# A change to a kernel

A Trainium2 kernel in raw Bass. Each change is traced through the code before it is run; then its result is given, and at the end why.

## The inputs

From the reference program:

~~~python
D_MODEL = 1024
BATCH = 1
SEQ = 256
DEPTH = 2
NSA_HEADS = 8
NSA_KV_GROUPS = 2
NSA_HPG = NSA_HEADS // NSA_KV_GROUPS
NSA_HEAD_DIM = 64
CMP_LEN = 32
CMP_STRIDE = 16
SLC_BLOCK = 64
N_SELECT = 16
WINDOW = 512
Q_BLOCK = 128
FORCE_SCORE = 1.0e4
RET_HEADS = 8
RET_QK_DIM = 64
RET_V_DIM = 128
RET_CHUNK = 128
ROPE_BASE = 10000.0
REL_BUCKETS = 32
REL_MAX_EXACT = 16
REL_MAX_DIST = 2048
N_EXPERTS = 16
N_GROUPS = 4
EXPERTS_PER_GROUP = N_EXPERTS // N_GROUPS
TOP_K = 2
D_EXPERT = 512
MOE_BLOCK = 128
DN_ALPHA = (2 * DEPTH) ** 0.25
DN_BETA = (8 * DEPTH) ** -0.25
LN_EPS = 1e-5
GN_EPS = 1e-5
NEG_INF = -1e30
W_NSA_Q = NSA_HEADS * NSA_HEAD_DIM
W_NSA_KV = NSA_KV_GROUPS * NSA_HEAD_DIM
W_NSA_GATE = NSA_HEADS * 3
W_RET_QK = RET_HEADS * RET_QK_DIM
W_RET_V = RET_HEADS * RET_V_DIM
IN_WIDTHS = (W_NSA_Q, W_NSA_KV, W_NSA_KV, W_NSA_KV, W_NSA_KV, W_NSA_KV, W_NSA_KV, W_NSA_GATE,
             W_RET_QK, W_RET_QK, W_RET_V, W_RET_V, D_MODEL, D_MODEL)
def setup_inputs(seed: int = 0) -> dict:
    key = jax.random.key(seed)
    ks = jax.random.split(key, 18)
    def nrm(k, shape, scale):
        return jax.random.normal(k, shape, jnp.float32) * scale
    return {
        'x': nrm(ks[0], (BATCH, SEQ, D_MODEL), 1.0),
        'w_in': nrm(ks[1], (DEPTH, D_MODEL, D_IN), D_MODEL ** -0.5),
        'cmp_pos': nrm(ks[2], (DEPTH, 2, CMP_LEN, NSA_HEAD_DIM), 0.1),
        'cmp_w1': nrm(ks[3], (DEPTH, 2, CMP_LEN * NSA_HEAD_DIM, NSA_HEAD_DIM), (CMP_LEN * NSA_HEAD_DIM) ** -0.5),
        'cmp_w2': nrm(ks[4], (DEPTH, 2, NSA_HEAD_DIM, NSA_HEAD_DIM), NSA_HEAD_DIM ** -0.5),
        'w_br_a': nrm(ks[5], (DEPTH, W_NSA_Q, D_MODEL), W_NSA_Q ** -0.5),
        'w_br_b': nrm(ks[6], (DEPTH, W_RET_V, D_MODEL), W_RET_V ** -0.5),
        'w_o': nrm(ks[7], (DEPTH, D_MODEL, D_MODEL), D_MODEL ** -0.5 * DN_BETA),
        'ln1_g': 1.0 + nrm(ks[8], (DEPTH, D_MODEL), 0.02),
        'ln1_b': nrm(ks[9], (DEPTH, D_MODEL), 0.02),
        'w_router': nrm(ks[10], (D_MODEL, N_EXPERTS), D_MODEL ** -0.5),
        'router_bias': nrm(ks[11], (N_EXPERTS,), 0.01),
        'moe_w_gate': nrm(ks[12], (DEPTH, N_EXPERTS, D_MODEL, D_EXPERT), D_MODEL ** -0.5),
        'moe_w_up': nrm(ks[13], (DEPTH, N_EXPERTS, D_MODEL, D_EXPERT), D_MODEL ** -0.5),
        'moe_w_down': nrm(ks[14], (DEPTH, N_EXPERTS, D_EXPERT, D_MODEL), D_EXPERT ** -0.5 * DN_BETA),
        'ln2_g': 1.0 + nrm(ks[15], (DEPTH, D_MODEL), 0.02),
        'ln2_b': nrm(ks[16], (DEPTH, D_MODEL), 0.02),
        'rel_bias': nrm(ks[17], (REL_BUCKETS, NSA_HEADS), 0.2),
    }
def setup_inputs(seed=0):
    import zlib
    import numpy as np
    out = dict(_drawn_inputs(seed))
    spreads = {}
    factors = {'rel_bias': 3.436}
    for name, (base, spread) in spreads.items():
        noise = np.random.default_rng([zlib.crc32(name.encode()), seed]).standard_normal(out[name].shape)
        drawn = base * np.exp(spread * noise) if base else spread * noise
        out[name] = __import__('jax').numpy.asarray(drawn.astype(out[name].dtype))
    for name, factor in factors.items():
        out[name] = (out[name] * factor).astype(out[name].dtype)
    return out
~~~

## The kernel

This version passes the check below. Parts that the changes do not touch are left out, as marked.

~~~python
import concourse.bass as bass
# ... lines 2 to 7 stand in the diff
P = 128
D = 1024
SEQ = 256
DEPTH = 2
NT = SEQ // P
KD = D // P
NH = 8
HD = 64
GROUPS = 2
# ... lines 17 to 19 left out
CP = 16
L2 = NLEN // 2
NE = 16
EG = 4
FE = 512
# ... lines 25 to 28 left out
SLOT = KD * 512
RING = 6
O_Q, O_KC, O_KW = 0, 512, 1024
O_QR, O_KR, O_VR, O_GR, O_MA, O_MB = 1304, 1816, 2328, 3352, 4376, 5400
ROW = 6424
CHUNKS = [("in", O_Q, 512), ("in", O_KC, 512), ("in", O_KW, 280), ("in", O_QR, 512), ("in", O_KR, 512),
          ("in", O_VR, 512), ("in", O_VR + 512, 512), ("in", O_GR, 512), ("in", O_GR + 512, 512),
          ("in", O_MA, 512), ("in", O_MA + 512, 512), ("br_a", 0, 1024),
# ... lines 37 to 43 stand in the diff
STEPS += [("q", 0), ("q", 1), ("kcvc",), ("ksvs",), ("kwvw",), ("gate",), ("win",), ("S", 0), ("qr", 0), ("N", 0), ("H",),
          ("qr", 1), ("KC",), ("VC",), ("CS",), ("S", 1), ("CN",), ("rot", 0), ("kr", 0), ("rot", 1), ("N", 1), ("CT",)]
_side = [("kr", 1)] + [("vr", c, t) for c in range(2) for t in range(NT)] \
    + [("gr", c, t) for c in range(2) for t in range(NT)]
# ... lines 48 to 57 left out
STEPS += [("ybT", t, c) for t in range(NT) for c in range(2)]
STEPS += [("wb", i) for i in range(4)]
for _t in range(NT):
    STEPS += [("wo", c, _t) for c in range(2)] + [("LN1", _t)]
# ... lines 62 to 67 stand in the diff
PJ = [s for s in STEPS if s[0] in ("q", "kcvc", "ksvs", "kwvw", "gate", "qr", "kr", "vr", "gr", "ma", "mb", "H", "KC")]
TP, SC, PV = [], [], []
for _s in STEPS:
    if _s[0] in ("xT", "CT", "ybT", "x1T"):
# ... lines 72 to 78 left out
    if _s[0] == "Y" or (_s[0] == "V" and _s[1] % 2):
        PV.append(_s)
PJ_AT = {s: i for i, s in enumerate(PJ)}
# ... lines 82 to 87 stand in the diff
FWD, FWD0, REV = 528, 272, 384
class Signal:
    def __init__(self, sem, per_layer, credit=0):
        self.sem, self.per_layer, self.credit = sem, per_layer, credit
    def at(self, l, n):
        return l * self.per_layer + n + self.credit
    def after(self, n):
        return n + self.credit
def build(nc, t):
# ... lines 97 to 114 stand in the diff
        gateb = vr[:].rearrange("p t d -> p (t d)").rearrange("p (b s) -> p b s", s=SEQ)
# ... lines 116 to 123 stand in the diff
        const = sb("const", NCONST)
        wrt = sb("wrt", KD, NE)
        bcmp = sb("bcmp", NT, NH, CP)
        scmp = sb("scmp", NT * NH, CP)
# ... lines 128 to 139 left out
        win = yflat[:, 1024:1024 + 2 * L2 * 30].rearrange("p (v l g c) -> p v l g c", v=2, l=L2, g=GROUPS)
        ybf = yb[:].rearrange("p t d -> p (t d)")
        rraw = ybf[:, 0:1024].rearrange("p (u b s) -> p u b s", u=2, b=2)
        rtmp = ybf[:, 1024:1536].rearrange("p (b s) -> p b s", b=2)
# ... lines 144 to 149 stand in the diff
        xg = yflat[:, 0:D].rearrange("p (k s) -> p k s", s=P)
        vflat = vr[:].rearrange("p t d -> p (t d)")
        ysb = vflat[:, 0:D]
        disp = vflat[:, D:D + 256].rearrange("p (t e s) -> p t e s", t=NT, e=2)
# ... lines 154 to 162 left out
        t["s_rb"] = sb("router_bias_rows", NE)[:]
# ... lines 164 to 166 left out
        at = [0]
# ... lines 168 to 177 left out
        rt = sb("rt", 12, NT, NE)
        npf = sb("passes_float", 4)
        pj = [bank(f"pj{i}") for i in range(2)]
# ... lines 181 to 190 stand in the diff
        pj_ready, pj_done = sem("pj_ready", len(PJ)), sem("pj_done", len(PJ))
        tp_ready, tp_done = sem("tp_ready", len(TP)), sem("tp_done", len(TP))
        sc_ready, sc_done = sem("sc_ready", len(SC)), sem("sc_done", len(SC))
        pv_ready, pv_done = sem("pv_ready", len(PV)), sem("pv_done", len(PV))
# ... lines 195 to 199 left out
        g_ready, u_ready, silu_done, h_ready = sem("g_ready"), sem("u_ready"), sem("silu_done"), sem("h_ready")
        dt_ready, dt_done = sem("dt_ready", 0, 1), sem("dt_done", 0, 1)
        ht_ready, ht_done = sem("ht_ready"), sem("ht_done", 0, 1)
        y_ready, y_done = sem("y_ready"), sem("y_done", 0, 2)
# ... lines 204 to 207 left out
        PITCH = REV + P
        SHIFTED = PITCH * P + P
        shift_dram = nc.dram_tensor("bias_shifted", [NH, SHIFTED], F32)
# ... lines 211 to 213 left out
        def chunk_source(l, n):
            kind, o, width = CHUNKS[n]
            if kind == "in":
                return w_in(l, o, width), KD * width
            if kind == "br_a":
# ... lines 219 to 231 stand in the diff
            else:
                eng.wait_ge(sc_ready.sem, sc_ready.at(l, SC_AT[LAST[n]] + 1))
        block = ctx.enter_context(nc.Block())
# ... lines 235 to 248 stand in the diff
                for i, freed in enumerate((g_ready, u_ready, y_ready)):
                    sp.wait_ge(freed.sem, freed.after(before * (2 if i == 2 else 1)))
                    sp.sem_inc(sp_paced.sem, 1)
                    for u in range(2):
                        load_expert(l, i, pair * 2 + u, u)
# ... lines 254 to 264 stand in the diff
                            sp.dma_start(x[:, tile, :], t["x"][0, tile * P:(tile + 1) * P, :]).then_inc(x_in.sem, 16)
                    src, floats = chunk_source(l, n)
# ... lines 267 to 273 stand in the diff
                sp.wait_ge(passes_ready.sem, passes_ready.at(l, 1))
                passes = sp.value_load(passes_sb[0:1, 0:1], min_val=1, max_val=SEQ // SLOTS)
                with sp.If(passes > 1):
                    with sp.Fori(1, passes) as r:
                        with sp.Fori(0, PAIRS) as pair:
                            load_pair(l, pair, sp.snap(pairs_before + r * PAIRS + pair))
                pairs_before = sp.snap(pairs_before + passes * PAIRS)
            for tile in range(NT):
                sp.wait_ge(x_ready.sem, x_ready.at(DEPTH - 1, 3 + tile))
                sp.dma_start(t["out"][0, tile * P:(tile + 1) * P, :], x[:, tile, :]).then_inc(out_done.sem, 16)
            sp.wait_ge(out_done.sem, 32)
        @block.gpsimd
        def _(pool):
            def zero_halves(l, buf, n):
# ... lines 288 to 293 stand in the diff
            pool.wait_ge(zero_once.sem, 1)
            for j in range(4):
                pool.dma_start(t["s_rel4"][32 * j:32 * j + 32, NH * j:NH * j + NH], t["rel_bias"]).then_inc(rel_in.sem, 16)
            pool.wait_ge(zero_once.sem, 3)
            for l in range(DEPTH):
                if l == 0:
                    zero_halves(l, qz, 0)
                    pool.wait_ge(setup_rows.sem, 1)
                    pool.dma_start(rows_dram[:, :], t["s_rows"]).then_inc(rows_out.sem, 16)
                    zero_halves(l, qrz, 2)
                    pool.wait_ge(rows_out.sem, 16)
# ... lines 305 to 311 stand in the diff
                for v in range(2):
                    pool.dma_start(cmpw[:, v], t["cmp_w1"][l, v].rearrange("(l q) m -> q l m", q=P)).then_inc(cw_in.sem, 16)
# ... lines 314 to 327 stand in the diff
        @block.tensor
        def _(pe):
            mm = pe.matmul
            pe.sem_inc(xg_ready.sem, xg_ready.credit)
            pe.sem_inc(dt_ready.sem, dt_ready.credit)
# ... lines 333 to 351 stand in the diff
                mm(sc[0][0:NH, 0:REV], t["s_rel4"][0:32, 0:NH], t["s_rev"], start=True, stop=True).then_inc(setup_mm.sem, 1)
                for qt in range(NT):
                    for c in range(0, CP, 4):
# ... lines 355 to 357 left out
                ins.then_inc(setup_mm.sem, 1)
            pairs_before = gathers_before = 0
            for l in range(DEPTH):
                for step in STEPS:
                    kind = step[0]
                    if kind in ("xT", "x1T", "ybT"):
                        _, tile, c = step
# ... lines 365 to 374 left out
                        src = yb if kind == "ybT" else x
# ... lines 376 to 381 left out
                    elif kind in ("q", "qr", "kr", "ma", "mb"):
                        i = step[1]
                        chunk = CHUNK_OF[kind] if kind in CHUNK_OF else (9 if kind == "ma" else 12) + i // 2
                        first = i % 2 == 0
# ... lines 386 to 405 stand in the diff
                        b = take(pj, pj_done, PJ_AT, l, step)
                        rows(0, b[:, 0:NG3], 2, 2 * P, NG3)
                        rows(1, b[:, NG3:2 * NG3], 2, 2 * P, NG3).then_inc(pj_ready.sem, 1)
                    elif kind in ("vr", "gr"):
                        _, c, tile = step
                        chunk = (5 if kind == "vr" else 7) + c
# ... lines 412 to 414 left out
                        rows(tile, b[:], chunk, 0, 512).then_inc(pj_ready.sem, 1)
# ... lines 416 to 454 left out
                    elif kind == "rot":
                        i = step[1]
                        src = ("qr", "kr")[i // 2], i % 2
# ... lines 458 to 508 left out
                    elif kind == "Y":
                        h = step[1]
                        if h == 0:
                            pe.wait_ge(pj_done.sem, pj_done.at(l, PJ_AT[("vr", 1, 1)] + 1))
                        pe.wait_ge(sc_done.sem, sc_done.at(l, SC_AT[("ST", h)] + 1))
                        b = take(pv, pv_done, PV_AT, l, step)
                        s = st[:, h % 2, :]
                        v = [vr[:, j, h * P:(h + 1) * P] for j in range(NT)]
                        mm(b[:, 0:P], s[:, 0:P], v[0], start=True, stop=True)
                        mm(b[:, P:SEQ], s[:, P:SEQ], v[0], start=True, stop=False)
                        mm(b[:, P:SEQ], s[:, SEQ:SEQ + P], v[1], start=False, stop=True).then_inc(pv_ready.sem, 1)
# ... lines 520 to 554 stand in the diff
                                     start=(k == 0), stop=(k == KD - 1))
                        ins.then_inc(sc_ready.sem, 1)
                    elif kind == "K":
# ... lines 558 to 564 left out
                        mm(b[:, 2 * NE:3 * NE], ones, oh[:, 1, :], start=False, stop=True).then_inc(sc_ready.sem, 1)
# ... lines 566 to 580 left out
                with pe.Fori(0, passes) as r:
# ... lines 582 to 586 left out
                    with pe.Fori(0, PAIRS) as pair:
# ... lines 588 to 594 left out
                        pe.wait_ge(xg_done.sem, xg_done.after(xn * 2 + 2))
                        for i, ready in enumerate((g_ready, u_ready)):
                            pe.wait_ge(landed_e[2 * i].sem, landed_e[2 * i].after(g * 32 + 32))
                            pe.wait_ge(landed_e[2 * i + 1].sem, landed_e[2 * i + 1].after(g * 32 + 32))
                            pe.wait_ge(acc_done.sem, acc_done.after(g * 4 - 3 + i))
                            pe.sem_inc(pe_paced.sem, 1)
# ... lines 601 to 607 stand in the diff
                        pe.wait_ge(h_ready.sem, h_ready.after(g + 1))
                        pe.wait_ge(ht_done.sem, ht_done.after(g))
# ... lines 610 to 613 left out
                        pe.wait_ge(acc_done.sem, acc_done.after(g * 4))
                        gather(1, pe.snap(xn + 1))
                        pe.wait_ge(ht_done.sem, ht_done.after(g + 1))
                        pe.wait_ge(landed_e[4].sem, landed_e[4].after(g * 32 + 32))
                        pe.wait_ge(landed_e[5].sem, landed_e[5].after(g * 32 + 32))
                        for half in range(2):
                            pe.wait_ge(y_done.sem, y_done.after(g * 2 - 1 + half))
                            pe.sem_inc(pe_paced.sem, 1)
# ... lines 622 to 628 stand in the diff
                            pe.wait_ge(y_done.sem, y_done.after(g * 2 + 1 + half))
                            if half == 1:
                                pe.wait_ge(xg_done.sem, xg_done.after(xn * 2 + 4))
# ... lines 632 to 635 left out
                pairs_before = pe.snap(pairs_before + passes * PAIRS)
                gathers_before = pe.snap(gathers_before + passes * (PAIRS + 1))
        @block.scalar
        def _(act):
            A = act.activation
# ... lines 641 to 646 left out
            act.dma_start(t["s_neg"], t["c_neg"]).then_inc(setup_in.sem, 16)
            pairs_before = gathers_before = 0
            for l in range(DEPTH):
                for step in STEPS:
                    kind = step[0]
                    if step in PJ_AT:
# ... lines 653 to 671 left out
                        elif kind == "kcvc":
                            for g in range(GROUPS):
                                src = pair[64 * g:64 * g + 64]
# ... lines 675 to 699 left out
                        elif kind == "mb":
                            ins = A(gateb[:, 2 * step[1]:2 * step[1] + 2, :], pair, ACT.Sigmoid)
                        ins.then_inc(pj_done.sem, 1)
# ... lines 703 to 714 stand in the diff
                        A(pcT[:], tp[i % 2][:, 0:SEQ], ACT.Copy).then_inc(tp_done.sem, 1)
                    elif kind == "T":
                        for half, (o, n) in enumerate(((0, 512), (512, 256))):
                            i = TP_AT[step + (half,)]
                            act.wait_ge(tp_ready.sem, tp_ready.at(l, i + 1))
                            A(pT[:, o:o + n], tp[i % 2][:, 0:n], ACT.Copy).then_inc(tp_done.sem, 1)
# ... lines 721 to 726 left out
                        act.wait_ge(soft_in.sem, soft_in.at(l, SOFT_AT[("S", h)] + 1))
# ... lines 728 to 771 left out
                pairs_before = act.snap(pairs_before + passes * PAIRS)
# ... lines 773 to 777 left out
        def _(dve):
# ... lines 779 to 798 left out
            def route(l, b):
# ... lines 800 to 846 left out
                TT(both, o1, o2, ALU.add).then_inc(oh_ready.sem, 1)
                v.wait_ge(oh_ready.sem, oh_ready.at(l, 1))
                then(TT(tmp, both, pr, ALU.mult))
# ... lines 850 to 862 stand in the diff
                    kind = step[0]
                    if step in SC_AT:
# ... lines 865 to 871 stand in the diff
                            for g in range(GROUPS):
                                src = bass.AP(kv2.tensor, kv2[:, a, g, 0:1].offset,
# ... lines 874 to 877 left out
                    elif kind == "VC":
                        blk = const[:, C_BLK:C_BLK + NH].rearrange("p (h d) -> p h d", d=1).broadcast_to([P, NH, HD])
                        v.tensor_tensor(vcz[:], b[:, 0:HD].rearrange("p (h d) -> p h d", h=1).broadcast_to([P, NH, HD]), blk,
                                        ALU.mult).then_inc(sc_done.sem, 1)
# ... lines 882 to 888 left out
                    elif kind == "CN":
# ... lines 890 to 895 left out
                        v.wait_ge(pj_done.sem, pj_done.at(l, PJ_AT[("gate",)] + 1))
                        then(v.tensor_tensor(crec.rearrange("p (t h) -> p t h", t=NT), crec.rearrange("p (t h) -> p t h", t=NT),
                                             gates[:, :, 0:NG3:3], ALU.mult))
                        v.tensor_tensor(scmp[:], scmp[:], crec.rearrange("p (n c) -> p n c", c=1).broadcast_to([P, NT * NH, CP]),
                                        ALU.mult).then_inc(p_ready.sem, 1)
# ... lines 901 to 908 stand in the diff
                            o = qt * SEQ
                            v.wait_ge(sc_ready.sem, sc_ready.at(l, i + 1))
                            v.tensor_tensor(s[:, o:o + 2 * n].rearrange("p (r k) -> p r k", r=2),
                                            sc[i % 2][:, 0:2 * n].rearrange("p (r k) -> p r k", r=2),
                                            bias[:, h:h + 1, SEQ - n:SEQ].broadcast_to([P, 2, n]), ALU.add).then_inc(sc_done.sem, 1)
                        v.wait_ge(sc_done.sem, sc_done.at(l, i))
                        v.tensor_reduce(nmax[:, 0:2], s[:, 0:SEQ].rearrange("p (r k) -> p r k", r=2), AX.X, ALU.max, negate=True)
                        v.wait_ge(sc_done.sem, sc_done.at(l, i + 1))
# ... lines 917 to 934 left out
                    elif kind == "rot":
                        r = step[1]
                        half = [P, 2, SEQ]
# ... lines 938 to 941 left out
                        if r < 2:
                            v.wait_ge(zeroed.sem, zeroed.at(l, 4))
                            v.tensor_tensor(qrz[0:64, 4 * r:4 * r + 4:2, :], rtmp[0:64], rsum[0:64], ALU.add)
                            v.tensor_tensor(qrz[64:P, 4 * r + 1:4 * r + 4:2, :], rtmp[64:P], rsum[64:P], ALU.add)\
                                .then_inc(sc_done.sem, 1)
                        else:
                            v.tensor_tensor(krT[:, 2 * (r - 2):2 * (r - 2) + 2, :], rtmp, rsum, ALU.add).then_inc(sc_done.sem, 1)
                        v.wait_ge(sc_done.sem, sc_done.at(l, i + 1))
                    elif kind == "ST":
# ... lines 951 to 958 stand in the diff
                    elif kind == "Y":
                        h = step[1]
                        i = PV_AT[step]
                        v.wait_ge(pv_ready.sem, pv_ready.at(l, i + 1))
                        v.tensor_copy(yraw[:, :, h * P:(h + 1) * P], pv[i % 2][:, 0:SEQ].rearrange("p (t d) -> p t d", t=NT))\
                            .then_inc(pv_done.sem, 1)
                        v.wait_ge(pv_done.sem, pv_done.at(l, i + 1))
# ... lines 966 to 984 left out
                        v.wait_ge(pj_done.sem, pj_done.at(l, PJ_AT[("gr", 1, 1)] + 1))
# ... lines 986 to 993 left out
                            v.wait_ge(pj_done.sem, pj_done.at(l, PJ_AT[("ma", j)] + 1))
                            v.tensor_tensor(m, product, m, ALU.mult).then_inc(sc_done.sem, 1)
                        else:
                            v.wait_ge(pj_done.sem, pj_done.at(l, PJ_AT[("mb", j)] + 1))
# ... lines 998 to 1000 left out
                    elif kind == "wo":
                        _, c, tile = step
# ... lines 1003 to 1006 left out
                        v.wait_ge(sc_done.sem, sc_done.at(l, SC_AT[("wo", 1, step[1])] + 1))
# ... lines 1008 to 1071 left out
                pairs_before = v.snap(pairs_before + passes * PAIRS)
# ... lines 1073 to 1077 left out
def _constants():
# ... lines 1079 to 1113 left out
    decay = np.where(diff[:, None, :] >= 0, np.exp(np.maximum(diff, 0)[:, None, :] * lg[None, :, None]), 0.0) * HD ** -0.5
    neg = np.where(np.arange(REV) > SEQ - 1, MASKED, 0.0)
    return {
        "c_pack": pack, "c_decay": decay.astype(f), "c_neg": np.tile(neg, (NH, 1)).astype(f),
# ... lines 1118 to 1140 left out
~~~

## The check

Each version is built for the chip and then run in the instruction-level simulator with its race detector on. The run must end, and the outputs must be finite and agree with the reference within bounds. A version can fail by a data race, a semaphore race, a deadlock, NaN or inf, wrong values, a read of memory that it has not written, or a refusal by the build. The simulator fills memory that was never written with NaN and refuses most reads of bytes that still belong to an earlier tile.

## Change 1, to the kernel above

~~~diff
--- before.py
+++ after.py
@@ -2,6 +2,7 @@
 from concourse import mybir
 from contextlib import ExitStack
 F32 = mybir.dt.float32
+F32R = mybir.dt.float32r
 ALU = mybir.AluOpType
 ACT = mybir.ActivationFunctionType
 AX = mybir.AxisListType
@@ -37,7 +38,8 @@
           ("in", O_MB, 512), ("in", O_MB + 512, 512), ("br_b", 0, 512), ("br_b", 512, 512),
           ("o", 0, 512), ("o", 512, 512)]
 NCH = len(CHUNKS)
-USES = NCH // RING
+MRAW = 4
+EXPERT_SLOT = (2, 3, 0, 1, 4, 5)
 SLOTS = 64
 PAIRS = NE // 2
 STEPS = [("xT", t, c) for t in range(NT) for c in range(2)]
@@ -62,6 +64,16 @@
 for _t in range(NT):
     STEPS += [("x1T", _t, c) for c in range(2)] + [("R", _t)]
 STEPS += [("route",), ("K",)]
+LAST = {0: ("q", 1), 1: ("ksvs",), 2: ("gate",), 3: ("qr", 1), 4: ("kr", 1), 5: ("vr", 0, 1), 6: ("vr", 1, 1),
+        7: ("gr", 0, 1), 8: ("gr", 1, 1), 9: ("ma", 1), 10: ("ma", 3), 11: ("wa", 3), 12: ("mb", 1),
+        13: ("mb", 3), 14: ("wb", 1), 15: ("wb", 3), 16: ("wo", 0, 1), 17: ("wo", 1, 1)}
+STEPS.insert(2, ("split", 0))
+STEPS.insert(5, ("split", 1))
+for _n in range(2, NCH):
+    STEPS.insert(STEPS.index(LAST[_n - 2]) + 1, ("split", _n))
+STEPS.insert(STEPS.index(("V", NH - 1)) + 1, ("yaS",))
+for _j in range(4):
+    STEPS.insert(STEPS.index(("wb", min(_j + 1, 3))) + 1 + (_j == 3), ("mS", _j))
 SOFT_AT = {s: i for i, s in enumerate([s for s in STEPS if s[0] in ("S", "CS", "route")])}
 EXP_AT = {s: i for i, s in enumerate([s for s in STEPS if s[0] in ("N", "CN", "route")])}
 CHUNK_OF = {"q": 0, "kcvc": 1, "ksvs": 1, "kwvw": 2, "gate": 2, "qr": 3, "kr": 4}
@@ -82,6 +94,7 @@
 TP_AT = {s: i for i, s in enumerate(TP)}
 SC_AT = {s: i for i, s in enumerate(SC)}
 PV_AT = {s: i for i, s in enumerate(PV)}
+LO_AT = {s: i for i, s in enumerate([s for s in TP if s[0] in ("xT", "ybT")])}
 C_ID, C_SWAP, C_COS, C_SIN, C_CADD, C_CMUL, C_BLK, C_EIDX, C_GIDX = 0, 128, 256, 512, 768, 800, 832, 840, 856
 C_TRI, C_ONES, C_IOTA = 860, 988, 1116
 NCONST = 1180
@@ -97,18 +110,25 @@
     with ExitStack() as ctx:
         def sb(name, *shape):
             return ctx.enter_context(nc.sbuf_tensor(name, [P, *shape], F32))
+        def sb_both(name, *shape):
+            tensor = sb(name, *shape)
+            size = 4
+            for n in shape:
+                size *= n
+            return tensor, nc.alloc_sbuf_tensor_at(name + "_r", [P, *shape], F32R, offset=nc.sbuf_base - size)
         def bank(name):
             return ctx.enter_context(nc.psum_tensor(name, [P, 512], F32))
         def sem(name, per_layer=0, credit=0):
             return Signal(ctx.enter_context(nc.semaphore(name)), per_layer, credit)
-        ring = sb("ring", RING, SLOT)
+        ring, ring_r = sb_both("ring", RING, SLOT)
         x = sb("x", NT, D)
-        xT = sb("xT", KD, SEQ)
-        merged = sb("merged", KD, SEQ)
+        xT, xT_r = sb_both("xT", KD, SEQ)
+        xhi, xhi_r = sb_both("xhi", KD, SEQ)
+        merged, merged_r = sb_both("merged", KD, SEQ)
         qz = merged
-        ybT = sb("ybT", KD, SEQ)
+        ybT, ybT_r = sb_both("ybT", KD, SEQ)
         qrz = ybT
-        lnw = sb("lnw", 2, D)
+        lnw, lnw_r = sb_both("lnw", 2, D)
         krT = lnw[:, 0, :].rearrange("p (b s) -> p b s", s=SEQ)
         yaT = lnw[:, 1, :].rearrange("p (b s) -> p b s", s=SEQ)
         vr = sb("vr", NT, D)
@@ -116,8 +136,8 @@
         yb = sb("yb", NT, D)
         yraw = sb("yraw", NT, D)
         bias = sb("bias", NH, SEQ)
-        decay = sb("decay", NH, SEQ)
-        kTd = sb("kTd", GROUPS, 2, SEQ)
+        decay = bias
+        kTd, kTd_r = sb_both("kTd", GROUPS, 2, SEQ)
         vn = sb("vn", NT, 2, P)
         sbuf_s = sb("scores", 768)
         pT = sb("pT", 768)
@@ -144,6 +164,13 @@
         rsum = ybf[:, 1536:2048].rearrange("p (b s) -> p b s", b=2)
         st = sbuf_s[:].rearrange("p (u n) -> p u n", u=2)
         scores = [sbuf_s[:], yflat[:, 0:768]]
+        x_parts = xhi_r, xT_r
+        yb_parts = xhi_r, ybT_r
+        ya_hi = kTd[:].rearrange("p g r s -> p (g r) s")
+        ya_hi_r = kTd_r[:].rearrange("p g r s -> p (g r) s")
+        yaT_r = lnw_r[:, 1, :].rearrange("p (b s) -> p b s", s=SEQ)
+        ya_parts = ya_hi_r, yaT_r
+        m_parts = xT_r, merged_r
         hs = ybf[:, 0:FE]
         hh = ybf[:, FE:2 * FE]
         hT = ybf[:, 2 * FE:3 * FE].rearrange("p (f s) -> p f s", s=P)
@@ -181,10 +208,13 @@
         tp = [bank(f"tp{i}") for i in range(2)]
         sc = [bank(f"sc{i}") for i in range(2)]
         pv = [bank(f"pv{i}") for i in range(2)]
-        landed = [sem(f"landed{i}", 32 * USES) for i in range(RING)]
+        landed = [sem(f"landed{i}", 32 * len(range(i, NCH, MRAW))) for i in range(MRAW)]
+        hi_done, split_done = sem("hi_done", 2 * NCH), sem("split_done", NCH)
+        lo_done, ya_hi_done, ya_lo_done, m_hi_done, m_lo_done = (
+            sem("lo_done", 8), sem("ya_hi_done", 1), sem("ya_lo_done", 1), sem("m_hi_done", 4), sem("m_lo_done", 4))
         landed_e = [sem(f"landed_expert{i}") for i in range(RING)]
         consts_in, setup_in, rel_in, x_in = sem("consts_in"), sem("setup_in"), sem("rel_in"), sem("x_in")
-        rows_out, bias_in, toep_in = sem("rows_out"), sem("bias_in"), sem("toep_in")
+        rows_out, router_in, toep_in, decay_in = sem("rows_out"), sem("router_in"), sem("toep_in", 16), sem("decay_in", 16)
         setup_mm, setup_rows, setup_bc, zero_once = sem("setup_mm"), sem("setup_rows"), sem("setup_bc"), sem("zero_once")
         cw_in, lnw_in = sem("cw_in", 96), sem("lnw_in", 64)
         zeroed = sem("zeroed", 4)
@@ -219,13 +249,13 @@
                 return t["w_br_a"][l].rearrange("(k p) n -> p k n", p=P), 4 * D
             name = "w_br_b" if kind == "br_b" else "w_o"
             return t[name][l].rearrange("(k p) n -> p k n", p=P)[:, :, o:o + width], KD * width
-        def slot(n, k, width):
-            return ring[:, n % RING, 0:k * width].rearrange("p (k n) -> p k n", k=k)
+        def slot(i, k, width, ring=ring):
+            return ring[:, i, 0:k * width].rearrange("p (k n) -> p k n", k=k)
+        def chunk_parts(n):
+            k, width = (4, D) if CHUNKS[n][0] == "br_a" else (KD, CHUNKS[n][2])
+            return slot(MRAW + n % 2, k, width, ring_r), slot(n % MRAW, k, width, ring_r)
         def weights_in(eng, l, n):
-            eng.wait_ge(landed[n % RING].sem, landed[n % RING].at(l, 32 * (n // RING + 1)))
-        LAST = {0: ("q", 1), 1: ("ksvs",), 2: ("gate",), 3: ("qr", 1), 4: ("kr", 1), 5: ("vr", 0, 1), 6: ("vr", 1, 1),
-                7: ("gr", 0, 1), 8: ("gr", 1, 1), 9: ("ma", 1), 10: ("ma", 3), 11: ("wa", 3), 12: ("mb", 1),
-                13: ("mb", 3), 14: ("wb", 1), 15: ("wb", 3), 16: ("wo", 0, 1), 17: ("wo", 1, 1)}
+            eng.wait_ge(split_done.sem, split_done.at(l, n + 1))
         def wait_chunk_used(eng, l, n):
             if LAST[n] in PJ_AT:
                 eng.wait_ge(pj_ready.sem, pj_ready.at(l, PJ_AT[LAST[n]] + 1))
@@ -235,14 +265,14 @@
         @block.sync
         def _(sp):
             def load(n, dst_floats, src, k, width):
-                dst = slot(n, k, width)
+                dst = slot(n % MRAW, k, width)
                 for a in (0, 64):
-                    sp.dma_start(dst[a:a + 64], src[a:a + 64]).then_inc(landed[n % RING].sem, 16)
+                    sp.dma_start(dst[a:a + 64], src[a:a + 64]).then_inc(landed[n % MRAW].sem, 16)
             def load_expert(l, i, e, u):
                 src = t[("moe_w_gate", "moe_w_up", "moe_w_down")[i]][l].rearrange("e a b -> (e a) b")
                 rows, width = (D, FE) if i < 2 else (FE, D)
                 src = src[bass.ds(e * rows, rows), :].rearrange("(k p) n -> p k n", p=P)
-                dst = slot(2 * i + u, rows // P, width)
+                dst = slot(EXPERT_SLOT[2 * i + u], rows // P, width)
                 for a in (0, 64):
                     sp.dma_start(dst[a:a + 64], src[a:a + 64]).then_inc(landed_e[2 * i + u].sem, 16)
             def load_pair(l, pair, before):
@@ -254,11 +284,11 @@
             pairs_before = 0
             for l in range(DEPTH):
                 for n in range(NCH):
-                    if n >= RING:
-                        wait_chunk_used(sp, l, n - RING)
+                    if n >= MRAW:
+                        wait_chunk_used(sp, l, n - MRAW)
                     elif l > 0 and n % 2 == 0:
-                        freed = (g_ready, u_ready, y_ready)[n // 2]
-                        sp.wait_ge(freed.sem, freed.after(pairs_before * (2 if n == 4 else 1)))
+                        freed = (u_ready, g_ready)[n // 2]
+                        sp.wait_ge(freed.sem, freed.after(pairs_before))
                         sp.sem_inc(sp_paced.sem, 1)
                     if l == 0 and n == 0:
                         for tile in range(NT):
@@ -267,7 +297,7 @@
                     load(n, floats, src, *((4, D) if CHUNKS[n][0] == "br_a" else (KD, CHUNKS[n][2])))
                 for i in range(3):
                     for u in range(2):
-                        wait_chunk_used(sp, l, NCH - RING + 2 * i + u)
+                        wait_chunk_used(sp, l, (NCH - 4 if i == 0 else NCH - 2) + u)
                         load_expert(l, i, u, u)
                 with sp.Fori(1, PAIRS) as pair:
                     load_pair(l, pair, sp.snap(pairs_before + pair))
@@ -288,6 +318,8 @@
                 for i, (rows, first) in enumerate(((slice(64, P), 0), (slice(0, 64), 1))):
                     pool.memset(buf[rows, first:NH:2, :], 0.0).then_inc(zeroed.sem, 1)
                     pool.wait_ge(zeroed.sem, zeroed.at(l, n + i + 1))
+            def load_bias():
+                pool.dma_start(bias[:], bass.AP(shift_dram, P - 1, [[PITCH, P], [SHIFTED, NH], [1, SEQ]])).then_inc(toep_in.sem, 16)
             pool.memset(t["s_rel4"], 0.0).then_inc(zero_once.sem, 1)
             pool.memset(kcd[:], 0.0).then_inc(zero_once.sem, 1)
             pool.memset(gv[:], 0.0).then_inc(zero_once.sem, 1)
@@ -305,7 +337,7 @@
                     pool.dma_start(bass.AP(shift_dram, 0, [[PITCH + 1, P], [SHIFTED, NH], [1, REV]]),
                                    bass.AP(rows_dram, 0, [[0, P], [REV, NH], [1, REV]])).then_inc(shift_out.sem, 16)
                     pool.wait_ge(shift_out.sem, 16)
-                    pool.dma_start(bias[:], bass.AP(shift_dram, P - 1, [[PITCH, P], [SHIFTED, NH], [1, SEQ]])).then_inc(toep_in.sem, 16)
+                    load_bias()
                 else:
                     pool.wait_ge(x_ready.sem, x_ready.at(l - 1, 4))
                     zero_halves(l, qz, 0)
@@ -314,14 +346,18 @@
                     pool.dma_start(w2[64 * v:64 * v + 64, :], t["cmp_w2"][l, v]).then_inc(cw_in.sem, 16)
                     pool.dma_start(pos[:, v, :], t["cmp_pos"][l, v]).then_inc(cw_in.sem, 16)
                 if l == 0:
-                    pool.dma_start(wrt[:], t["w_router"].rearrange("(k p) e -> p k e", p=P)).then_inc(bias_in.sem, 16)
-                    pool.dma_start(t["s_rb"], t["router_bias"].rearrange("(a e) -> a e", a=1).broadcast_to([P, NE])).then_inc(bias_in.sem, 16)
-                    pool.dma_start(decay[:], t["c_decay"]).then_inc(bias_in.sem, 16)
+                    pool.dma_start(wrt[:], t["w_router"].rearrange("(k p) e -> p k e", p=P)).then_inc(router_in.sem, 16)
+                    pool.dma_start(t["s_rb"], t["router_bias"].rearrange("(a e) -> a e", a=1).broadcast_to([P, NE])).then_inc(router_in.sem, 16)
                 else:
                     zero_halves(l, qrz, 2)
+                pool.wait_ge(sc_done.sem, sc_done.at(l, SC_AT[("S", NH - 1, NT - 1)] + 1))
+                pool.dma_start(decay[:], t["c_decay"]).then_inc(decay_in.sem, 16)
                 pool.wait_ge(sc_ready.sem, sc_ready.at(l, SC_AT[("wa", 3)] + 1))
                 for i, name in enumerate(("ln1_g", "ln1_b")):
                     pool.dma_start(lnw[:, i, :], t[name][l:l + 1, :].broadcast_to([P, D])).then_inc(lnw_in.sem, 16)
+                if l < DEPTH - 1:
+                    pool.wait_ge(sc_done.sem, sc_done.at(l, SC_AT[("ST", NH - 1)] + 1))
+                    load_bias()
                 pool.wait_ge(x_ready.sem, x_ready.at(l, 2))
                 for i, name in enumerate(("ln2_g", "ln2_b")):
                     pool.dma_start(lnw[:, i, :], t[name][l:l + 1, :].broadcast_to([P, D])).then_inc(lnw_in.sem, 16)
@@ -333,19 +369,21 @@
             def take(banks, done, index, l, step):
                 i = index[step]
                 pe.wait_ge(done.sem, done.at(l, max(i - 1, 0)))
+                if index is TP_AT and i >= 2 and TP[i - 2] in LO_AT:
+                    pe.wait_ge(lo_done.sem, lo_done.at(l, LO_AT[TP[i - 2]] + 1))
                 return banks[i % 2]
-            def columns(l, step, bankap, chunk, col, off):
-                w = slot(chunk, KD, CHUNKS[chunk][2])
-                for k in range(KD):
-                    ins = mm(bankap[:, off:off + SEQ], w[:, k, col:col + P], xT[:, k, :], start=(k == 0), stop=(k == KD - 1))
+            def split_product(out, stationary, moving, nk):
+                for k in range(nk):
+                    for n, (a, b) in enumerate(((0, 0), (0, 1), (1, 0))):
+                        ins = mm(out, stationary(a, k), moving(b, k), start=(k == 0 and n == 0), stop=(k == nk - 1 and n == 2))
                 return ins
-            def rows(tile, out, chunk, col, width, lhs=None):
-                w = slot(chunk, KD, CHUNKS[chunk][2])
-                lhs = xT if lhs is None else lhs
-                for k in range(KD):
-                    ins = mm(out, lhs[:, k, tile * P:(tile + 1) * P], w[:, k, col:col + width],
-                             start=(k == 0), stop=(k == KD - 1))
-                return ins
+            def columns(out, chunk, col, parts=x_parts, nk=KD):
+                w = chunk_parts(chunk)
+                return split_product(out, lambda a, k: w[a][:, k, col:col + P], lambda b, k: parts[b][:, k, :], nk)
+            def rows(tile, out, chunk, col, width, parts=x_parts):
+                w = chunk_parts(chunk)
+                return split_product(out, lambda a, k: parts[a][:, k, tile * P:(tile + 1) * P],
+                                     lambda b, k: w[b][:, k, col:col + width], KD)
             def bias_products():
                 pe.wait_ge(rel_in.sem, 64)
                 pe.wait_ge(setup_in.sem, 48)
@@ -386,20 +424,20 @@
                         if first:
                             weights_in(pe, l, chunk)
                         if kind == "q" and i == 0:
-                            pe.wait_ge(tp_done.sem, tp_done.at(l, TP_AT[("xT", 1, 1)] + 1))
+                            pe.wait_ge(lo_done.sem, lo_done.at(l, LO_AT[("xT", 1, 1)] + 1))
                         b = take(pj, pj_done, PJ_AT, l, step)
-                        columns(l, step, b, chunk, (i % 2) * SEQ, 0)
-                        columns(l, step, b, chunk, (i % 2) * SEQ + P, SEQ).then_inc(pj_ready.sem, 1)
+                        columns(b[:, 0:SEQ], chunk, (i % 2) * SEQ)
+                        columns(b[:, SEQ:2 * SEQ], chunk, (i % 2) * SEQ + P).then_inc(pj_ready.sem, 1)
                     elif kind == "kcvc":
                         weights_in(pe, l, 1)
                         b = take(pj, pj_done, PJ_AT, l, step)
-                        columns(l, step, b, 1, 0, 0)
-                        columns(l, step, b, 1, P, SEQ).then_inc(pj_ready.sem, 1)
+                        columns(b[:, 0:SEQ], 1, 0)
+                        columns(b[:, SEQ:2 * SEQ], 1, P).then_inc(pj_ready.sem, 1)
                     elif kind in ("ksvs", "kwvw"):
                         chunk, col = (1, 2 * P) if kind == "ksvs" else (2, 0)
                         weights_in(pe, l, chunk)
                         b = take(pj, pj_done, PJ_AT, l, step)
-                        columns(l, step, b, chunk, col, 0)
+                        columns(b[:, 0:SEQ], chunk, col)
                         rows(0, b[:, SEQ:SEQ + P], chunk, col + P, P)
                         rows(1, b[:, SEQ + P:SEQ + 2 * P], chunk, col + P, P).then_inc(pj_ready.sem, 1)
                     elif kind == "gate":
@@ -520,35 +558,32 @@
                     elif kind in ("wa", "wb"):
                         i = step[1]
                         if kind == "wa":
-                            w, rhs, nk, col = slot(11, 4, D), yaT, 4, 2 * i * P
+                            chunk, parts, nk, col = 11, ya_parts, 4, 2 * i * P
                             if i == 0:
                                 weights_in(pe, l, 11)
-                                pe.wait_ge(pv_done.sem, pv_done.at(l, PV_AT[("V", NH - 1)] + 1))
+                                pe.wait_ge(ya_lo_done.sem, ya_lo_done.at(l, 1))
                         else:
-                            w, rhs, nk, col = slot(14 + i // 2, KD, 512), ybT, KD, 2 * (i % 2) * P
+                            chunk, parts, nk, col = 14 + i // 2, yb_parts, KD, 2 * (i % 2) * P
                             if i % 2 == 0:
-                                weights_in(pe, l, 14 + i // 2)
+                                weights_in(pe, l, chunk)
                             if i == 0:
-                                pe.wait_ge(tp_done.sem, tp_done.at(l, TP_AT[("ybT", 1, 1)] + 1))
+                                pe.wait_ge(lo_done.sem, lo_done.at(l, LO_AT[("ybT", 1, 1)] + 1))
                         b = take(sc, sc_done, SC_AT, l, step)
-                        for j in range(2):
-                            for k in range(nk):
-                                ins = mm(b[:, j * SEQ:(j + 1) * SEQ], w[:, k, col + j * P:col + (j + 1) * P], rhs[:, k, :],
-                                         start=(k == 0), stop=(k == nk - 1))
-                        ins.then_inc(sc_ready.sem, 1)
+                        columns(b[:, 0:SEQ], chunk, col, parts, nk)
+                        columns(b[:, SEQ:2 * SEQ], chunk, col + P, parts, nk).then_inc(sc_ready.sem, 1)
                     elif kind == "wo":
                         _, c, tile = step
                         if tile == 0:
                             weights_in(pe, l, 16 + c)
                         if c == 0 and tile == 0:
-                            pe.wait_ge(sc_done.sem, sc_done.at(l, SC_AT[("wb", 3)] + 1))
+                            pe.wait_ge(m_lo_done.sem, m_lo_done.at(l, 4))
                         b = take(sc, sc_done, SC_AT, l, step)
-                        rows(tile, b[:], 16 + c, 0, 512, merged).then_inc(sc_ready.sem, 1)
+                        rows(tile, b[:], 16 + c, 0, 512, m_parts).then_inc(sc_ready.sem, 1)
                     elif kind == "R":
                         tile = step[1]
                         pe.wait_ge(tp_done.sem, tp_done.at(l, TP_AT[("x1T", tile, 1)] + 1))
                         if l == 0 and tile == 0:
-                            pe.wait_ge(bias_in.sem, 48)
+                            pe.wait_ge(router_in.sem, 32)
                         b = take(sc, sc_done, SC_AT, l, step)
                         for k in range(KD):
                             ins = mm(b[:, 0:NE], xT[:, k, tile * P:(tile + 1) * P], wrt[:, k, :],
@@ -601,7 +636,7 @@
                             for k in range(KD):
                                 for u in range(2):
                                     ins = mm(pj[i][64 * u:64 * u + 64, :], xg[:, k, 64 * u:64 * u + 64],
-                                             slot(2 * i + u, KD, FE)[:, k, :], start=(k == 0), stop=(k == KD - 1))
+                                             slot(EXPERT_SLOT[2 * i + u], KD, FE)[:, k, :], start=(k == 0), stop=(k == KD - 1))
                             ins.then_inc(ready.sem, 1)
                         pe.wait_ge(acc_done.sem, acc_done.after(g * 4 - 1))
                         gather(0, pe.snap(xn + 1))
@@ -622,7 +657,7 @@
                             for f in range(4):
                                 for u in range(2):
                                     ins = mm(sc[half][64 * u:64 * u + 64, :], hT[:, f, 64 * u:64 * u + 64],
-                                             slot(4 + u, 4, D)[:, f, half * 512:(half + 1) * 512], start=(f == 0), stop=(f == 3))
+                                             slot(EXPERT_SLOT[4 + u], 4, D)[:, f, half * 512:(half + 1) * 512], start=(f == 0), stop=(f == 3))
                             ins.then_inc(y_ready.sem, 1)
                         pe.wait_ge(dt_done.sem, dt_done.after(g + 1))
                         for half in range(2):
@@ -703,12 +738,26 @@
                     elif kind in ("xT", "x1T", "ybT"):
                         _, tile, c = step
                         i = TP_AT[step]
-                        if kind == "ybT" and c == 0 and tile == 0:
-                            pass
                         act.wait_ge(tp_ready.sem, tp_ready.at(l, i + 1))
-                        dst = ybT if kind == "ybT" else xT
+                        dst = xT if kind == "x1T" else xhi_r
                         A(dst[:, 4 * c:4 * c + 4, tile * P:(tile + 1) * P], tp[i % 2][:].rearrange("p (b s) -> p b s", b=4),
                           ACT.Copy).then_inc(tp_done.sem, 1)
+                    elif kind == "split":
+                        n = step[1]
+                        act.wait_ge(landed[n % MRAW].sem, landed[n % MRAW].at(l, 32 * (n // MRAW + 1)))
+                        if n >= 2:
+                            wait_chunk_used(act, l, n - 2)
+                        floats = chunk_source(l, n)[1]
+                        for half in range(2):
+                            o = slice(half * floats // 2, (half + 1) * floats // 2)
+                            A(ring_r[:, MRAW + n % 2, o], ring[:, n % MRAW, o], ACT.Copy).then_inc(hi_done.sem, 1)
+                    elif kind == "yaS":
+                        act.wait_ge(pv_done.sem, pv_done.at(l, PV_AT[("V", NH - 1)] + 1))
+                        A(ya_hi_r, yaT, ACT.Copy).then_inc(ya_hi_done.sem, 1)
+                    elif kind == "mS":
+                        j = 2 * step[1]
+                        act.wait_ge(sc_done.sem, sc_done.at(l, SC_AT[("wb", step[1])] + 1))
+                        A(xT_r[:, j:j + 2, :], merged[:, j:j + 2, :], ACT.Copy).then_inc(m_hi_done.sem, 1)
                     elif kind == "CT":
                         i = TP_AT[step]
                         act.wait_ge(tp_ready.sem, tp_ready.at(l, i + 1))
@@ -850,13 +899,14 @@
                 then(v.tensor_reduce(s2, tmp, AX.X, ALU.add))
                 then(v.reciprocal(s2b, s2))
                 then(TT(w, tmp, b2(s2b), ALU.mult))
-            dve.wait_ge(setup_mm.sem, 1)
-            v.tensor_tensor(t["s_rows"], sc[0][0:NH, 0:REV], t["s_neg"], ALU.add).then_inc(setup_rows.sem, 1)
-            dve.wait_ge(setup_mm.sem, 2)
-            cadd = const[:, C_CADD:C_CADD + NT * CP].rearrange("p (t a c) -> p t a c", t=NT, a=1)
+            def bias_sums():
+                dve.wait_ge(setup_mm.sem, 1)
+                v.tensor_tensor(t["s_rows"], sc[0][0:NH, 0:REV], t["s_neg"], ALU.add).then_inc(setup_rows.sem, 1)
+                dve.wait_ge(setup_mm.sem, 2)
+                cadd = const[:, C_CADD:C_CADD + NT * CP].rearrange("p (t a c) -> p t a c", t=NT, a=1)
+                v.tensor_tensor(bcmp[:], sc[1][:, 0:NT * NH * CP].rearrange("p (t c h) -> p t h c", t=NT, c=CP),
+                                cadd.broadcast_to([P, NT, NH, CP]), ALU.add).then_inc(setup_bc.sem, 1)
             cmul = const[:, C_CMUL:C_CMUL + NT * CP].rearrange("p (t a c) -> p t a c", t=NT, a=1)
-            v.tensor_tensor(bcmp[:], sc[1][:, 0:NT * NH * CP].rearrange("p (t c h) -> p t h c", t=NT, c=CP),
-                            cadd.broadcast_to([P, NT, NH, CP]), ALU.add).then_inc(setup_bc.sem, 1)
             pairs_before = gathers_before = passes_before = 0
             for l in range(DEPTH):
                 for step in STEPS:
@@ -865,7 +915,33 @@
                         i = SC_AT[step]
                         b = sc[i % 2]
                         v.wait_ge(sc_ready.sem, sc_ready.at(l, i + 1))
-                    if kind == "win":
+                    if kind in ("xT", "ybT"):
+                        _, tile, c = step
+                        i = TP_AT[step]
+                        part = (slice(None), slice(4 * c, 4 * c + 4), slice(tile * P, (tile + 1) * P))
+                        v.wait_ge(tp_done.sem, tp_done.at(l, i + 1))
+                        v.tensor_tensor((xT_r if kind == "xT" else ybT_r)[part], tp[i % 2][:].rearrange("p (b s) -> p b s", b=4),
+                                        xhi[part], ALU.subtract).then_inc(lo_done.sem, 1)
+                        if l == 0 and step == ("xT", NT - 1, 1):
+                            bias_sums()
+                    elif kind == "split":
+                        n = step[1]
+                        floats = chunk_source(l, n)[1]
+                        for half in range(2):
+                            o = slice(half * floats // 2, (half + 1) * floats // 2)
+                            v.wait_ge(hi_done.sem, hi_done.at(l, 2 * n + half + 1))
+                            raw = ring[:, n % MRAW, o]
+                            ins = v.tensor_tensor(ring_r[:, n % MRAW, o], raw, ring[:, MRAW + n % 2, o], ALU.subtract)
+                        ins.then_inc(split_done.sem, 1)
+                    elif kind == "yaS":
+                        v.wait_ge(ya_hi_done.sem, ya_hi_done.at(l, 1))
+                        v.tensor_tensor(yaT_r, yaT, ya_hi, ALU.subtract).then_inc(ya_lo_done.sem, 1)
+                    elif kind == "mS":
+                        j = 2 * step[1]
+                        v.wait_ge(m_hi_done.sem, m_hi_done.at(l, step[1] + 1))
+                        m = merged[:, j:j + 2, :]
+                        v.tensor_tensor(merged_r[:, j:j + 2, :], m, xT[:, j:j + 2, :], ALU.subtract).then_inc(m_lo_done.sem, 1)
+                    elif kind == "win":
                         v.wait_ge(pj_done.sem, pj_done.at(l, PJ_AT[("kcvc",)] + 1))
                         v.wait_ge(cw_in.sem, cw_in.at(l, 96))
                         for a in range(2):
@@ -901,8 +977,8 @@
                     elif kind == "S":
                         h = step[1]
                         s = scores[h % 2]
-                        if l == 0 and h == 0:
-                            v.wait_ge(toep_in.sem, 16)
+                        if h == 0:
+                            v.wait_ge(toep_in.sem, toep_in.at(l, 16))
                         for qt in range(NT):
                             i = SC_AT[step + (qt,)]
                             n = (qt + 1) * P
@@ -951,8 +1027,8 @@
                         h = step[1]
                         if h >= 2:
                             v.wait_ge(pv_ready.sem, pv_ready.at(l, PV_AT[("Y", h - 2)] + 1))
-                        if l == 0 and h == 0:
-                            dve.wait_ge(bias_in.sem, 48)
+                        if h == 0:
+                            v.wait_ge(decay_in.sem, decay_in.at(l, 16))
                         s = st[:, h % 2, :]
                         v.tensor_tensor(s[:, 0:SEQ], b[:, 0:SEQ], decay[:, h, :], ALU.mult)
                         v.tensor_tensor(s[:, SEQ:SEQ + P], b[:, SEQ:SEQ + P], decay[:, h, 0:P], ALU.mult).then_inc(sc_done.sem, 1)
~~~

### Trace

**Step 1, the hunks.**
- F32R is added. `USES` becomes `MRAW = 4` and `EXPERT_SLOT`. `LAST` moves up. Steps `split`, `yaS` and `mS` are inserted, and `LO_AT` is new.
- `sb_both` makes F32R twins of ring, xT, xhi, merged, ybT, lnw and kTd. `xhi` is new. `decay = bias`. The part pairs are `x_parts`, `yb_parts`, `ya_parts` and `m_parts`.
- `landed` shrinks to four. New semaphores are hi_done, split_done, lo_done, ya_*_done, m_*_done, router_in and decay_in. toep_in becomes per layer.
- SP: raw chunks go to `n % MRAW` and experts to permuted slots, with new freeing waits.
- Pool: bias, decay and bias again are loaded into one buffer.
- PE: products become three-term F32R. `take` also waits for lo_done.
- ACT writes the high parts. DVE writes the low parts. `bias_sums` moves into the step loop, and toep/decay waits change.

**Step 2, space and twins.** `xhi` adds 8·256·4 = 8192 bytes per partition and the dropped `decay` removes 8192, so net growth is zero. The twin offset is `nc.sbuf_base - size` directly after the allocation, which is the tensor's own start if the allocator advances upward; sizes (98304, 8192, 4096) are round. Semaphores grow by 6.

**Step 3, inserted order.** The first four steps are xT. `insert(2)` and `insert(5)` give xT00, xT01, split0, xT10, xT11, split1, q0, q1, split2, kcvc, ksvs, split3, kwvw, gate, split4. Chunk 2 is first used at kwvw, after split2. Chunk 3 is first used at qr0, after split3. Chunk 4 is used at kr0, after split4. At the end: wb0, wb1, mS0, split16, wb2, mS1, wb3, mS2, mS3, split17, wo. Could split13, placed after `("wa", 3)`, come after mb2, so that PE waits for ever? Lines 48 to 57 are left out. The chunk list places br_a (11) ahead of 12 and 13, which fits wa before mb; the printed lines show no cycle.

**Step 4, ring slots.** Layer 0: chunk 0 raw is in slot 0, high in slot 4. Chunk 1 uses 1 and 5, chunk 2 uses 2 and 4. ACT's split2 writes slot 4 after `wait_chunk_used(act, l, n - 2)`, so after q1. SP loads chunk 4 into slot 0 after chunk 0 is used. landed[0] gets chunks 0, 4, 8, 12, 16, hence 160 per layer, and chunk 16 waits for 32·5 = 160. landed[2] gets four, 128. Two chunks never share a semaphore in flight, since chunk n+4 starts only after PE used n, which followed landed, hi_done and split_done.

DVE subtracts half 0 in place while ACT reads half 1: for width 512 these are floats 0..2047 and 2048..4095, disjoint; for width 280 the halves are 1120 each.

**Step 5, experts.** Gate goes to slots 2, 3 and waits for chunks 14, 15, which are 14%4=2 and 15%4=3. Up goes to 0, 1 and waits for 16, 17. Down goes to 4, 5, the high halves of 16, 17, and waits for both. PE uses the same `EXPERT_SLOT`. Next layer, chunks 0, 1 wait for `u_ready` and chunks 2, 3 for `g_ready`, matching the owners. What protects slots 4, 5 from ACT's split0 in layer 1? ACT first waits for tp_ready of layer-1 xT; PE issues those transposes behind all expert products, and matmuls complete in program order, as the Trainium skill's TensorE page says.

**Step 6, transposes.** ACT writes xhi, then DVE waits `tp_done.at(l, i + 1)` and reads the same bank, so the two readers never meet in one bank. PE at i=2 waits lo_done 1 besides tp_done 1, so bank 0 is free of both. After the four ybT, the first two x1T get the same protection through `TP[i - 2] in LO_AT`. lo_done is 8 per layer, matching 4+4. q0 waits for 4.

Could DVE's old setup wait block this? `bias_sums` now runs after the fourth subtraction, so lo_done 1 to 4 do not depend on it. The PE call site of `bias_products` is left out; a call by q0 or earlier is compatible, since split0 precedes it on DVE.

**Step 7, reused operands.** xhi is rewritten by ybT on ACT after tp_ready, which follows the mb products on PE because mb must be done for wb and ybT directly precedes wb. xT gets merged's high part after `sc_done` of wb j; all xT readers precede wb, and wb reads xhi and ybT. The old code let PE read merged after sc_done of wb3, so that count covers a complete merged. x1T overwrites xT after PE's wo products. ya_hi lies in kTd, 4×256 as yaT; ACT waits pv_done of V7, behind every score product. The low half replaces yaT in lnw[1]; Pool's LN load waits sc_ready of wa3, after its last reader.

**Step 8, bias and decay.** Pool loads decay after sc_done of `("S", 7, 1)`, whose instruction is the last bias read; VectorE is FIFO. ST waits decay_in 16, then 32. Could ST0 precede S7 in STEPS and deadlock? `st` is `sbuf_s`, the same bytes as `scores[0]`, and the order itself is unseen; sharing the score buffer favours retention after the heads. bias returns after sc_done of ST7, and layer 1's S waits `toep_in.at(1, 16)` = 32. Layer 1 then loads decay again with no third bias load.

The removed bias_in wait also covered `s_rb` on DVE. PE waits `router_in` 32 before R, and DVE reads the router sums after sc_ready, so that order survives transitively.

**Step 9, products.** `columns` takes stationary w[a] and moving parts[b]; pairs are hi·hi, hi·lo, lo·hi, start only on the first, stop on k=nk-1, n=2. Two groups share a bank in sequence, the first closed before the second starts, so cleared bits do not lose data. Both operands are F32R, each written as F32R by ACT or DVE, output fp32, at most 512 columns. R keeps fp32 on xT, written as fp32 by x1T. The dropped lo·lo term is of second order. The Trainium skill does not say how many bits F32R keeps, but the remainder is carried too.

**Step 10, weighing.** No printed line gives a fault. The riskiest new access is decay overwriting bias, closed by `pool.wait_ge(sc_done.sem, ...("S", NH - 1, NT - 1)...)` and the per-layer toep_in. Remaining risk is deadlock from hidden step order, or a builder rule on F32R. The forecast is a pass.

Verdict before the run: it passes the check (chance of passing: 77 in 100).

### Result

The version read memory that it had not written, or went out of bounds.

~~~text
RuntimeError: Attempt to read data for sbuf tensor xhi (id: 11) accessed memory that's potentially conflicting with
  - xhi_r_51 (line 118, 
~~~

## Trying a fix

The message says that a read through the handle `xhi` met bytes held by `xhi_r_51`, the twin allocated over it; the rest, after `line 118,`, is cut. ACT writes the high part with `dst = xT if kind == "x1T" else xhi_r`, waits are in order, and then DVE subtracts `xhi[part]`. No printed line ever writes `xhi` under its own name, and to the simulator that handle's bytes are held by `xhi_r`. The change set this off with `sb_both` and the fp32-named read. Three other subtractions repeat the slip: `ring[:, MRAW + n % 2, o]` after a `ring_r` write, `ya_hi` after `ya_hi_r`, and `xT[:, j:j + 2, :]` after `xT_r`. Each read has to name the handle that wrote the bytes. Changing the reads keeps the writes in F32R, which the matmuls need; changing the writes would move the fault to PE.

~~~diff
--- before.py
+++ after.py
@@ -922,5 +922,5 @@
                         v.wait_ge(tp_done.sem, tp_done.at(l, i + 1))
                         v.tensor_tensor((xT_r if kind == "xT" else ybT_r)[part], tp[i % 2][:].rearrange("p (b s) -> p b s", b=4),
-                                        xhi[part], ALU.subtract).then_inc(lo_done.sem, 1)
+                                        xhi_r[part], ALU.subtract).then_inc(lo_done.sem, 1)
                         if l == 0 and step == ("xT", NT - 1, 1):
                             bias_sums()
@@ -932,14 +932,14 @@
                             v.wait_ge(hi_done.sem, hi_done.at(l, 2 * n + half + 1))
                             raw = ring[:, n % MRAW, o]
-                            ins = v.tensor_tensor(ring_r[:, n % MRAW, o], raw, ring[:, MRAW + n % 2, o], ALU.subtract)
+                            ins = v.tensor_tensor(ring_r[:, n % MRAW, o], raw, ring_r[:, MRAW + n % 2, o], ALU.subtract)
                         ins.then_inc(split_done.sem, 1)
                     elif kind == "yaS":
                         v.wait_ge(ya_hi_done.sem, ya_hi_done.at(l, 1))
-                        v.tensor_tensor(yaT_r, yaT, ya_hi, ALU.subtract).then_inc(ya_lo_done.sem, 1)
+                        v.tensor_tensor(yaT_r, yaT, ya_hi_r, ALU.subtract).then_inc(ya_lo_done.sem, 1)
                     elif kind == "mS":
                         j = 2 * step[1]
                         v.wait_ge(m_hi_done.sem, m_hi_done.at(l, step[1] + 1))
                         m = merged[:, j:j + 2, :]
-                        v.tensor_tensor(merged_r[:, j:j + 2, :], m, xT[:, j:j + 2, :], ALU.subtract).then_inc(m_lo_done.sem, 1)
+                        v.tensor_tensor(merged_r[:, j:j + 2, :], m, xT_r[:, j:j + 2, :], ALU.subtract).then_inc(m_lo_done.sem, 1)
                     elif kind == "win":
                         v.wait_ge(pj_done.sem, pj_done.at(l, PJ_AT[("kcvc",)] + 1))
~~~

All four subtractions now read the high part through the handle that ACT wrote, at the same addresses and behind the same waits, so space and counts stay as they are. The new element is a VectorE input of F32R beside one of fp32. The larger risk is a later reuse: fp32 writes to ring, merged and xT must take the bytes back from their twins, and the step order in left-out lines may hide a deadlock. A pass is more likely than not. Chance of passing: 66 in 100.

The patched version passed the check.

The run confirms that reading the high parts through their `_r` twins satisfies the check, and that later fp32 writes to the shared bytes are accepted. It tests no hunk alone, so the `ring_r`, `ya_hi_r` and `xT_r` edits are not each shown to be needed. The patch only quiets the check: addresses, waits and order are as before. It gives up nothing of the change; the patched version was not run on a chip.

## Why change 1 failed

The deciding rule, implied by the refusal and the passing run, is that most reads of bytes last written through one allocation are refused when made through an overlapping one. Before the change there were no twins, so writer and reader shared one handle. Time order was never at issue, since `v.wait_ge(tp_done.sem, tp_done.at(l, i + 1))` stands before the read. By the code, a chip would fetch the same bytes after the same wait, so only the checker objects.

The trace in hindsight. Step 2 left the first gap: it argued, on the condition that the allocator advances upward, that the twins share an address and stopped, as if equal bytes made the two names interchangeable. Steps 4, 6 and 7 then checked slots, waits and overwrites but never the name on each side. Step 6 says "ACT writes xhi, then DVE waits", while the code writes `xhi_r`; that wording hid the mismatch. The check's own text says that most reads of bytes that still belong to an earlier tile are refused. A list of writers and readers by name would have shown `xhi` with no writer. Step 10's "No printed line gives a fault" is false, since the printed `xhi[part], ALU.subtract` is the refused kind of read. It also ranked `decay` over `bias` as the riskiest access, yet that pair is one tensor, not two allocations. The recounted numbers hold: net semaphores plus 6, 160 for `landed[0]`, no net growth in bytes.

To carry over. When a change lays a second SBUF tensor over another, for another dtype or for any other reason, list for every read the name of the last writer of those bytes. A read through the other name is refused here even with a correct wait; a read through the written tensor passed.
